# A change to a kernel

A Trainium2 kernel in raw Bass. Each change is traced through the code before it is run; then its result is given, and at the end why.

## The inputs

From the reference program:

~~~python
D_MODEL = 1024
BATCH = 1
SEQ = 256
DEPTH = 2
N_MIXERS = 4
D_FF = 2816
MEM_LEN = 256
X_HEADS = 4
X_HEAD_DIM = 128
X_WIDTH = X_HEADS * X_HEAD_DIM
POOL_WINDOWS = (2, 4, 8, 16)
POOL_GROUPS = len(POOL_WINDOWS)
POOL_GROUP_DIM = D_MODEL // POOL_GROUPS
DIFF_HEAD_DIM = 64
DIFF_HEADS = D_MODEL // (2 * DIFF_HEAD_DIM)
DIFF_QK = DIFF_HEADS * 2 * DIFF_HEAD_DIM
DIFF_V = DIFF_HEADS * 2 * DIFF_HEAD_DIM
Q_BLOCK = 128
MLSTM_HEADS = 4
MLSTM_HEAD_DIM = D_MODEL // MLSTM_HEADS
MLSTM_CONV = 4
MLSTM_CHUNK = 64
GLA_HEADS = 4
GLA_KEY_DIM = D_MODEL // 2 // GLA_HEADS
GLA_VALUE_DIM = D_MODEL // GLA_HEADS
GLA_GATE_RANK = 16
GLA_TAU = 16.0
GLA_CHUNK = 64
NORM_EPS = 1e-6
SUBLN_EPS = 1e-5
POOL_IN = D_MODEL + X_WIDTH
DIFF_IN = 2 * DIFF_QK + DIFF_V + X_WIDTH
MLSTM_IN = 4 * D_MODEL + 2 * MLSTM_HEADS + X_WIDTH
GLA_IN = 2 * GLA_HEADS * GLA_KEY_DIM + 2 * D_MODEL + GLA_GATE_RANK + X_WIDTH
MIX_OUT = D_MODEL + X_WIDTH
DEPTH_2 = 1
HEAD_DIM = 64
MOBA_HEADS = 8
def setup_inputs(seed=0):
    out = dict(first_inputs(seed))
    for name, value in second_inputs(seed + 1).items():
        if name != "x":
            out[name + "_2"] = value
    return out
def setup_inputs(seed=0):
    import zlib
    import numpy as np
    out = dict(_drawn_inputs(seed))
    spreads = {}
    factors = {'mem_norm_g': 6.435,
     'b_ada_2': 3.271,
     'norm_attn_2': 6.142,
     'norm_ffn_2': 6.134,
     'norm_final_2': 2.776}
    for name, (base, spread) in spreads.items():
        noise = np.random.default_rng([zlib.crc32(name.encode()), seed]).standard_normal(out[name].shape)
        drawn = base * np.exp(spread * noise) if base else spread * noise
        out[name] = __import__('jax').numpy.asarray(drawn.astype(out[name].dtype))
    for name, factor in factors.items():
        out[name] = (out[name] * factor).astype(out[name].dtype)
    return out
~~~

## The kernel

This version passes the check below. Parts that the changes do not touch are left out, as marked.

~~~python
import math
import concourse.bass as bass
from concourse import mybir
from contextlib import ExitStack
F32 = mybir.dt.float32
F32R = mybir.dt.float32r
I32 = mybir.dt.int32
U32 = mybir.dt.uint32
ALU = mybir.AluOpType
ACT = mybir.ActivationFunctionType
AX = mybir.AxisListType
D = 1024
T = 256
KT = D // 128
FF = 2816
FT = FF // 128
# ... lines 17 to 24 left out
def bucket_ranges():
    starts = [*range(16), 16, 23, 32, 46, 64, 91, 128, 182]
    return [(b, s, (starts[b + 1] if b + 1 < len(starts) else T)) for b, s in enumerate(starts)]
def program(nc, a, out):
# ... lines 29 to 36 left out
    ones = sb("ones", [128, 128])
    cols = sb("cols", [128, 104])
    modc = sb("modc", [128, 48])
    badac = sb("badac", [128, 48])
    silc = sb("silc", [128, KT])
    eps = sb("eps", [128, 4])
    gmod = sb("gmod", [128, 2 * KT])
    rstd = sb("rstd", [128, T])
# ... lines 45 to 53 left out
    actH = sb("actH", [128, FT, T], F32R, stage_a)
    actL = sb("actL", [128, FT, T], F32R, stage_a)
# ... lines 56 to 60 left out
    late_u = sb("late_u", [128, 2, NG, D])
    late_v = sb("late_v", [128, 2, NG, D])
    xtok = sb("xtok", [128, 2, D])
    g2d = sb("g2d", [128, KT, 128])
    g2bc = sb("g2bc", [128, D])
    htok1 = sb("htok1", [128, D])
    early_u = sb("early_u", [128, 2, NG, D])
    early_v = sb("early_v", [128, 2, NG, D])
# ... lines 69 to 78 left out
    PX = ctx.enter_context(nc.psum_tensor("PX", [128, 2, 1024], F32))
    PA = [ctx.enter_context(nc.psum_tensor(f"P{i}", [128, 512], F32)) for i in range(4)]
    PXF = PX.rearrange("p a b -> p (a b)")
    P = PA + [PX[:, i // 2, (i % 2) * 512:(i % 2) * 512 + 512] for i in range(4)]
# ... lines 83 to 85 left out
    def view(at, *shape):
# ... lines 87 to 91 left out
        return v.rearrange(f"p ({' '.join(names)}) -> p {' '.join(names)}",
                           **dict(zip(names[1:], shape[1:])))
    NT = view(0, KT, T)
    LB = view(0, 2, 4, T)
    GUP = view(0, 2, 2, T)
# ... lines 97 to 100 left out
    xin, memin, memT = view(MX, 2, D), view(MX + 2048, 2, D), view(MX + 4096, KT, T)
# ... lines 102 to 113 left out
    dQ, dK, dV = view(MX, 8, T), view(MX + 2048, 8, T), view(MX + 4096, 2, D)
# ... lines 115 to 138 left out
    tmpf = view(MX + 2048, D)
# ... lines 140 to 146 left out
    CALL_AT = {n: c + 2 for c, n in enumerate(CHOSEN)}
# ... lines 148 to 152 left out
    gfin = view(MX + 6144, D)
# ... lines 154 to 157 left out
    names = """x_landed mem_landed rows_landed rel_spread rel_landed rel_stored iden_ready const_ready x_tr x_in mem_tr mem_in
        cols_tr cols_ready silc_ready hi_ready lo_ready half_used bank_free sq_ready ss_ready std_ready
        hn_ready hh_ready hl_ready sil_ready act_hi act_lo x_ready dve_chain pool_chain ada_landed ada_sum
        ada_done mod_ready gmod_ready lam_landed lam_ready lam_exp neglam_ready inv_ready pad_ready pooled_ready pool_hi pool_lo
# ... lines 162 to 167 left out
    S = {n: sem(n) for n in names}
# ... lines 169 to 190 left out
        if kind == "cols":
            return b.rearrange("p (k n) -> p k n", k=KT)
        if kind == "pair":
            return b.rearrange("p (k g n) -> p k g n", k=KT, g=2)
        return b
    def add_rows(w, kts):
        for i in range(0, len(kts), 2):
# ... lines 198 to 204 stand in the diff
        n = sum(c[1] for c in chunks[c0:])
        phases[name] = dict(U=state["U"], C=c0, n=n, nc=len(chunks) - c0)
        state["U"] += n
    def cols_phase(name, w, starts, index=False):
        def add():
            if index:
                chunks.append(("cols", 2, [kview(w)[:, :, 3072:3328]], "index"))
# ... lines 212 to 214 left out
        phases[name]["E"] = state["E"]
        state["E"] += phases[name]["n"]
    def ffn(i, f):
        def up():
# ... lines 219 to 221 left out
        phase(f"up{i}{f}", up)
        phases[f"up{i}{f}"]["E"] = state["E"]
        state["E"] += phases[f"up{i}{f}"]["n"]
        phase(f"down{i}{f}", lambda: add_rows(a["ffn_w_down"][i, f], range(0, FT, 2)))
# ... lines 226 to 234 left out
    phases["group"]["E"] = state["E"]
    state["E"] += 4
    phase("pool_out", lambda: add_rows(a["pool_w_out"][0], [0, 2, 4, 6]))
    ffn(0, 1)
    ffn(1, 0)
    cols_phase("diff_in", a["diff_w_in"][0], [3072, 3328] + [n0 for i in range(0, 1024, 256) for n0 in (i, 1024 + i, 2048 + i)])
# ... lines 241 to 248 left out
    for c, ch in enumerate(chunks):
        half_of += [(c, h) for h in range(ch[1])]
    last_half = [max(u for u, (cc, _) in enumerate(half_of) if cc == c) for c in range(len(chunks))]
    slot_loads = []
    total = [0, 0]
    for c, ch in enumerate(chunks):
# ... lines 255 to 257 left out
    X_AFTER = {n: 4 * (i + 1) for i, n in enumerate(
        ["input", "down00", "pool_out", "down01", "down10", "diff_out", "down11", "final", "out2"])}
    ATT = dict(mem0=0, mem1=4, diff=8, moba=16, dsa=24)
    NORMS = dict(up00=(0, G_NORM, 0), mem=(1, G_MEM, 1), pool_in=(2, G_NORM + 8, 2), up01=(3, G_NORM + 16, 3),
                 up10=(4, G_NORM + 24, 4), diff_in=(5, G_NORM + 32, 5), up11=(6, G_NORM + 40, 6), final=(7, G_FIN, None),
                 in2=(8, None, 7), wq=(9, None, 8))
    def operands(name):
        if name == "pool_in":
            return actH[:, 12:12 + KT], actL[:, 12:12 + KT]
# ... lines 267 to 272 stand in the diff
        if kind in ("mem0", "mem1"):
            l = int(kind[3])
            xq = xq1 if l else xq0
            return [dict(a=ATT[kind] + h, qk=[(xq[:, h], memK[:, l, h])], v=lambda s, h=h: memV[:, l, s, h * 128:h * 128 + 128],
                         scale=128.0 ** -0.5, base=0, rows=(0, 128), tile=8 + h, bias=None, split=True) for h in range(4)]
        if kind == "diff":
            return [dict(a=ATT[kind] + h, qk=[(dQ[64 * c:64 * c + 64, h], dK[64 * c:64 * c + 64, h]) for c in range(2)],
                         v=lambda s, h=h: dV[:, s, h * 128:h * 128 + 128], scale=0.125, base=0, rows=(0, 128), tile=h,
                         bias=bias1[:, h % 2], bias_sem=(S["bias_ready"], h + 1), split=False, head=h) for h in range(8)]
# ... lines 282 to 289 stand in the diff
            return xq1[:, 2 * j:2 * j + 2]
        i, part = divmod(j - 2, 3)
        return dV[:, :, i * 256:i * 256 + 256] if part == 2 else (dQ, dK)[part][:, 2 * i:2 * i + 2]
    def dest_in2(j):
        i, part = divmod(j - 2, 3)
        if part == 2:
            return hV[:, :, i * 256:i * 256 + 256]
        return (hQ, hK)[part][:, 2 * i:2 * i + 2]
    def is_values(name, j):
        return name in ("diff_in", "in2") and j >= 2 and (j - 2) % 3 == 2
# ... lines 300 to 319 left out
    def _(sp):
# ... lines 321 to 330 left out
        def load(c):
# ... lines 332 to 334 left out
            for q, src in enumerate(parts):
# ... lines 336 to 344 left out
        def load_up(i, f):
            p = phases[f"up{i}{f}"]
            for c in range(3):
                load(p["C"] + c)
# ... lines 349 to 351 left out
            with sp.Fori(0, 4) as r:
                for j in range(2):
                    c = 3 + j
                    sp.wait_ge(S["lo_ready"], r * 4 + last_half[p["C"] + c - 2] + 1)
                    for g in range(2):
                        sp.dma_start(raw_dst_of((p["C"] + c) % 2, "pair", g),
                                     w[:, :, bass.ds(r * 512 + (g * FF + c * 256), 256)]).then_inc(raw_landed[(p["C"] + c) % 2], 16)
        for name, p in phases.items():
            if name.startswith("up"):
                load_up(int(name[2]), int(name[3]))
            else:
                for c in range(p["C"], p["C"] + p["nc"]):
# ... lines 364 to 371 left out
    def _(pool):
# ... lines 373 to 378 left out
        nc.gpsimd.memset(eps[:, 0:1], 1e-6)
        nc.gpsimd.memset(eps[:, 1:2], 1e-5)
        nc.gpsimd.memset(ones[:], 1.0).then_inc(S["const_ready"], 1)
# ... lines 382 to 419 left out
        def ada_pairs(first, n):
            with pool.Fori(0, n) as r:
                for m in range(2):
                    i = 2 * first + m
                    pool.wait_ge(S["ada_done"], r * 2 + (i - 1))
                    nc.gpsimd.tensor_tensor(small[:, 61:62], ones[:, 0:1], ones[:, 0:1], ALU.add)
# ... lines 426 to 429 left out
        pool.wait_ge(S["x_ready"], X_AFTER["pool_out"])
# ... lines 431 to 444 left out
        def bias_rows(i):
            for c in range(2):
                for t, cols_of_t in enumerate(PAIR_SUM):
# ... lines 448 to 491 left out
    def _(pe):
        mm = nc.tensor.matmul
        def product(o, wh, wl, xh, xl, first, last, skip=False):
            mm(o, wh, xh, start=first, stop=False, skip_group_check=skip)
            mm(o, wh, xl, start=False, stop=False, skip_group_check=skip)
            return mm(o, wl, xh, start=False, stop=last, skip_group_check=skip)
        def cols_half(U, u, E, e, wait_bank=True, pieces=None, between=None, name=None):
# ... lines 499 to 505 stand in the diff
            for i, (b, k) in enumerate(order):
                if i == KT and between:
                    between()
                if pieces is not None and i % 4 == 0:
                    pe.wait_ge(S["hl_ready"], 4 * pieces + k // 2 + 1)
                c = k * 256 + b * 128
                last = product(P[bank0(name) + e][:, b * 256:b * 256 + 256], WH[:, u, c:c + 128], WL[:, u, c:c + 128],
                               xh[:, k], xl[:, k], k == 0 and (b == 0 or pieces is None), k == KT - 1, pieces is not None)
            last.then_inc(S["half_used"], 1)
        def values_half(U, E, name=None):
            u, e = U % 2, bank0(name) - 4 + E % 2
            pe.wait_ge(S["lo_ready"], U + 1)
            pe.wait_ge(S["bank_free"], E - 1)
            for t in range(2):
                o = P[4 + e][:, t * 256:t * 256 + 256]
                for k in range(KT):
                    w = slice(k * 256, k * 256 + 256)
                    xh, xl = hTh[:, k, t * 128:t * 128 + 128], hTl[:, k, t * 128:t * 128 + 128]
                    mm(o, xh, WH[:, u, w], start=(k == 0), stop=False)
                    mm(o, xh, WL[:, u, w], start=False, stop=False)
                    last = mm(o, xl, WH[:, u, w], start=False, stop=(k == KT - 1))
# ... lines 527 to 543 left out
                        last = one(kk, d)
            last.then_inc(S["half_used"], 1)
        def ada(name, h):
            i = ADA.get((name, h))
            if i is None:
                return
            pe.wait_ge(S["ada_sum"], 4 * i + 4)
            if i == 8:
                pe.wait_ge(S["rcol_ready"], 1)
            if i:
                pe.wait_ge(S["mod_ready"], i)
            for j in range(4):
                last = mm(P[7][:, j:j + 1], adaS[:, i % 2, j * 128:j * 128 + 128], ones[:, 0:1], start=True, stop=True)
            last.then_inc(S["ada_done"], 1)
        def norm(name):
            n = NORMS[name][0]
            if n:
                pe.wait_ge(S["std_ready"], n)
            for q in range(4):
                pe.wait_ge(S["sq_ready"], 4 * n + q + 1)
                for k in (2 * q, 2 * q + 1):
                    last = mm(P[6][:, 0:T], ones[:], NT[:, k], start=(k == 0), stop=(k == KT - 1))
            last.then_inc(S["ss_ready"], 1)
        def split_ready(name):
            pe.wait_ge(S["hl_ready"], 4 * (NORMS[name][2] + 1))
        def first_halves(name):
            n, _, m = NORMS[name]
            U, E = phases[name]["U"], phases[name]["E"]
            def statistics():
# ... lines 573 to 581 stand in the diff
                after_first()
            p = phases[f"up{i}{f}"]
# ... lines 584 to 590 stand in the diff
                if before_down:
                    before_down(v)
                rows_half(p["U"] + v, 2 * v, v == 0, v == FT // 2 - 1)
                ada(f"down{i}{f}", v)
        def attention(units, dense):
            def scores(x, before=None):
                a = x["a"]
                both_one = before is not None and len(x["qk"]) == len(before["qk"]) == 1
# ... lines 599 to 601 left out
                if "need" in x:
                    pe.wait_ge(S["bank_free"], x["need"])
                for c, (q, k) in enumerate(x["qk"]):
                    b = x["base"] + (c if len(x["qk"]) == 2 else a % 2)
                    for t in range(2):
                        last = mm(P[b][:, t * T:t * T + T], q[:, t * 128:t * 128 + 128], k, start=True, stop=True)
# ... lines 608 to 620 left out
            def weighted(x):
# ... lines 622 to 625 left out
                for s in range(2):
                    last = mm(P[x["base"] + 3][x["rows"][0]:x["rows"][1], 0:T], x["v"](s), PTS[:, a % 2, s],
# ... lines 628 to 638 left out
        def half(name, j):
# ... lines 640 to 642 left out
            else:
                cols_half(p["U"] + j, (p["U"] + j) % 2, p["E"] + j, (p["E"] + j) % 2, name=name)
            ada(name, j)
# ... lines 646 to 655 left out
        pe.wait_ge(S["x_landed"], 16)
        rows_to_columns(xin, "x_tr")
        pe.wait_ge(S["rows_landed"], 9 * 16)
        pe.wait_ge(S["x_ready"], 1)
        nc.tensor.transpose(P[0][:, 0:97], rows1[0:97, :], ident[0:97, 0:97])
        nc.tensor.transpose(P[0][:, 128:176], rows2[0:48, :], ident[0:48, 0:48]).then_inc(S["cols_tr"], 1)
        def mem_transposes():
# ... lines 663 to 668 stand in the diff
                pe.wait_ge(S["std_ready"], 1)
                pe.wait_ge(S["sqs_ready"], NORMS["mem"][2] + 1)
                mm(P[6][:, 0:T], ones[:], NT[:, 0], start=True, stop=True).then_inc(S["ss_ready"], 1)
            if v == 0:
                pe.wait_ge(S["mem_in"], 4)
        ffn(0, 0, mem_transposes, mem_statistics)
        split_ready("mem")
        for l in range(2):
            p = phases[f"kv{l}"]
            for j in range(2):
                U, E = p["U"] + j, p["E"] + j
                cols_half(U, U % 2, E, E % 2)
# ... lines 681 to 683 left out
        pe.wait_ge(S["bank_free"], phases["pool_in"]["E"] + 2)
# ... lines 685 to 691 left out
        for g in range(4):
            U, E = p["U"] + g // 2, p["E"] + g
            pe.wait_ge(S["lo_ready"], U + 1)
            pe.wait_ge(S["bank_free"], E - 1)
            for b in range(2):
                for c in range(2):
                    w = ((g % 2) * 2 + c) * 256 + b * 128
                    last = product(P[4 + E % 2][:, b * 256:b * 256 + 256], WH[:, U % 2, w:w + 128], WL[:, U % 2, w:w + 128],
                                   hTh[:, 2 * g + c], hTl[:, 2 * g + c], c == 0, c == 1)
            last.then_inc(S["group_done" if g % 2 == 0 else "half_used"], 1)
        p = phases["pool_out"]
# ... lines 703 to 708 stand in the diff
        half("diff_in", 2)
        pe.wait_ge(S["rstd_made"], NORMS["diff_in"][2])
        pe.wait_ge(S["mod_ready"], 8)
        for t in range(2):
            last = nc.tensor.transpose(P[7][:, t * 128:t * 128 + 128], rstd[:, t * 128:t * 128 + 128], ident[:])
        last.then_inc(S["rcol_tr"], 1)
        half("diff_in", 3)
        pe.wait_ge(S["bank_free"], phases["diff_in"]["E"] + 4)
        def dense_diff(i):
            if i in DIFF_SLOTS:
                half("diff_in", DIFF_SLOTS[i])
        attention_units = heads_of("mem1") + heads_of("diff")
        for n in (6, 8, 10):
            attention_units[n]["need"] = phases["diff_in"]["E"] + 4 + 3 * (n // 2 - 2)
        attention(attention_units, dense_diff)
        p = phases["diff_out"]
# ... lines 725 to 731 stand in the diff
        rows_half(p["U"] + 1, 10, False, False)
        for v in range(4):
            pe.wait_ge(S["on_lo"], v + 1)
            rows_half(p["U"] + 2 + v, 2 * v, False, v == 3)
        ffn(1, 1)
        pe.wait_ge(S["mod_ready"], 12)
        pe.wait_ge(S["std_ready"], NORMS["final"][0])
        for q in range(4):
            for i, (b, squares) in enumerate(((6, NT), (7, NT2))):
                pe.wait_ge(S["sq_ready"], 4 * NORMS["final"][0] + 2 * q + i + 1)
                for k in (2 * q, 2 * q + 1):
                    last = mm(P[b][:, 0:T], ones[:], squares[:, k], start=(k == 0), stop=(k == KT - 1))
                if q == 3:
                    last.then_inc(S["ss_ready"], 1)
        p = phases["in2"]
        cols_half(p["U"], p["U"] % 2, p["E"], p["E"] % 2, pieces=NORMS["in2"][2], name="in2")
        U, E = p["U"] + 1, p["E"] + 1
        u, o = U % 2, P[bank0("in2") + E % 2]
        pe.wait_ge(S["lo_ready"], U + 1)
        pe.wait_ge(S["bank_free"], E - 1)
# ... lines 752 to 754 left out
        for t in range(2):
            for k in range(KT):
# ... lines 757 to 759 left out
                mm(ot, xh, WH[:, u, w], start=(k == 0), stop=False)
                mm(ot, xh, WL[:, u, w], start=False, stop=False)
                last = mm(ot, xl, WH[:, u, w], start=False, stop=(k == KT - 1))
# ... lines 763 to 765 left out
        mm(P[6][:, 0:T], ones[:], relu2[:, 0], start=True, stop=True).then_inc(S["ik_ss"], 1)
        half("in2", 3)
        pe.wait_ge(S["ik_ready"], 1)
        for t in range(2):
            for h in (0, 2, 1, 3):
                r = slice(64 * (h % 2), 64 * (h % 2) + 64)
                last = mm(P[4 + 2 * t + h % 2][:, (h // 2) * T:(h // 2) * T + T], iQ[r, h // 2, t * 128:t * 128 + 128], iK[r, :],
# ... lines 773 to 777 left out
        def pair_scores(i):
            a = ATT["moba"] + i
            pe.wait_ge(S["logits_ready"], a)
            pe.wait_ge(S["bank_free"], p["E"] + 4 + 3 * (i // 2))
            for c in range(2):
                r = slice(64 * c, 64 * c + 64)
                for t, cols_of_t in enumerate(PAIR_SUM):
                    last = mm(P[4 + c][:, cols_of_t], hQ[r, i, t * 128:t * 128 + 128], hK[r, i, 0:128 + 128 * t], start=True, stop=True)
# ... lines 786 to 796 left out
        def pair_weighted(i):
            a = ATT["moba"] + i
            pe.wait_ge(S["pt_ready"], a + 1)
            pe.wait_ge(S["bank_free"], p["E"] + 5 + 3 * (i // 2))
            for c in range(2):
                r, h = slice(64 * c, 64 * c + 64), 2 * i + c
                mm(P[7][r, T:2 * T], hV[:, 0, h * 64:h * 64 + 64], PTP[:, a % 2, c * T:c * T + T], start=True, stop=False,
                   skip_group_check=True)
                last = mm(P[7][r, T + 128:2 * T], hV[:, 1, h * 64:h * 64 + 64], PTP[:, a % 2, 2 * T + c * 128:2 * T + c * 128 + 128],
# ... lines 806 to 811 left out
        for i in range(PAIRS + 1):
# ... lines 813 to 818 left out
            if i in OUT2_SLOTS:
                if OUT2_SLOTS[i] == 0:
                    pe.wait_ge(S["bank_free"], p["E"] + 14)
# ... lines 822 to 827 left out
        for q, b in enumerate((4, 5, 7, 0)):
# ... lines 829 to 833 left out
        for n, b in enumerate((6, 7, 1, 2)):
            for k in range(4):
                last = nc.tensor.transpose(P[b][:, k * 128:k * 128 + 128],
                                           NT[:, 4 * (n % 2) + k, (n // 2) * 128:(n // 2) * 128 + 128], ident[:])
            last.then_inc(S["htok_tr"], 1)
        p = phases["wq"]
        def subkey_scores(j):
# ... lines 841 to 843 left out
            pe.wait_ge(S["bank_free"], p["E"] + j + 1)
            if j >= 2:
                pe.wait_ge(S["s_ready"], j - 1)
            for t in range(2):
                for b in range(2):
                    last = mm(P[2 + j % 2][:, t * 256 + b * 128:t * 256 + b * 128 + 128], pQ[:, j % 4, b, t * 128:t * 128 + 128],
                              skT[:, 2 * j + b], start=True, stop=True)
            last.then_inc(S["sk_scores"], 1)
        def experts(n, r=0):
# ... lines 853 to 857 left out
            for i in range(NG):
                if last_group:
                    pe.wait_ge(last_landed[i], 16)
                for q in range(2):
                    last = mm(P[2 * t + q][:], diag[:, n % 2, i], rows_v(n)[:, i, q * 512:q * 512 + 512],
# ... lines 863 to 872 left out
        for j in range(8):
            U, E = p["U"] + j, p["E"] + j
            cols_half(U, U % 2, E, E % 2, pieces=None if j else NORMS["wq"][2],
                      between=(lambda: subkey_scores(0)) if j == 1 else None)
# ... lines 877 to 882 left out
        pe.wait_ge(S["bank_free"], p["E"] + p["n"])
# ... lines 884 to 888 left out
        for k in range(KT):
            last = mm(P[4 + k // 4][:, (k % 4) * 128:(k % 4) * 128 + 128], ones[:], g2d[:, k], start=True, stop=True)
# ... lines 891 to 899 left out
    def _(act):
        copy = ACT.Copy
        def split(U):
            if U >= len(half_of):
                return
            c, h = half_of[U]
            kind = chunks[c][0]
            if U >= 2:
                act.wait_ge(S["half_used"], U - 1)
            act.wait_ge(raw_landed[c % 2], slot_loads[c])
            if kind == "group":
                nc.scalar.activation(WH[:, U % 2, 0:1024], WR[:, c % 2, h * 1024:h * 1024 + 1024], copy).then_inc(S["hi_ready"], 1)
            else:
                nc.scalar.activation(split_view(WH, U % 2, kind), raw(c % 2, kind, h), copy).then_inc(S["hi_ready"], 1)
# ... lines 914 to 918 left out
        def norm(name, src, ready, base, between=None):
            n, _, m = NORMS[name]
            for q in range(4):
                act.wait_ge(S[ready], base + q + 1)
                nc.scalar.activation(NT[:, 2 * q:2 * q + 2], src[:, 2 * q:2 * q + 2], ACT.Square).then_inc(S["sq_ready"], 1)
            act.wait_ge(S["ss_ready"], n + 1)
            nc.scalar.activation(rstd[:], P[6][:, 0:T], ACT.Sqrt, bias=eps[:, 0:1], scale=1.0 / D).then_inc(S["std_ready"], 1)
            if m is None:
                return
            if between:
                between()
            act.wait_ge(S["half_used"], phases[name]["U"])
            for q in range(4):
                act.wait_ge(S["hn_ready"], 4 * HN[name] + q + 1)
                nc.scalar.activation(hTh[:, 2 * q:2 * q + 2], NT[:, 2 * q:2 * q + 2], copy).then_inc(S["hh_ready"], 1)
        def late_norm(name, base):
            n, gain, m = NORMS[name]
            xh = operands(name)[0]
            for q in range(4):
                act.wait_ge(S["x_ready"], base + q + 1)
                for k in (2 * q, 2 * q + 1):
                    last = nc.scalar.activation(xh[:, k], xT[:, k], copy, scale=cols[:, gain + k:gain + k + 1])
                last.then_inc(S["hh_ready"], 1)
                if q == 0 and name == "up00":
                    split(0)
            split(phases["kv0" if name == "pool_in" else name]["U"] + 1)
            for q in range(4):
                nc.scalar.activation(NT[:, 2 * q:2 * q + 2], xT[:, 2 * q:2 * q + 2], ACT.Square).then_inc(S["sq_ready"], 1)
# ... lines 947 to 953 stand in the diff
                act.wait_ge(S["prod_ready"], s - 1)
            nc.scalar.activation(SIL[:, j % 2], GUP[:, j % 2, 0], ACT.Silu).then_inc(S["sil_ready"], 1)
        def hi_act(s, j, tile):
            act.wait_ge(S["prod_ready"], s)
            nc.scalar.activation(tile, PRD[:, j % 2], copy).then_inc(S["act_hi"], 1)
        def ffn(i, f, base, first=None, between=None):
            late_norm(f"up{i}{f}", base)
            if first:
                first()
            p = phases[f"up{i}{f}"]
            U, E, s0 = p["U"], p["E"], FT * (2 * i + f)
            def step(j):
                split(U + j + 2)
                if j == 0:
                    late_std(f"up{i}{f}")
# ... lines 969 to 973 left out
            if between:
                between(-1)
# ... lines 976 to 983 left out
            p = phases[f"down{i}{f}"]
            for v in range(p["n"] - (f"down{i}{f}" != "down11")):
                split(p["U"] + v + 2)
                if between:
                    between(v)
        def attention(units, dense):
            def exps(x):
                a, n = x["a"], 2 * len(x["qk"])
                act.wait_ge(S["neg_max"], a + 1)
                for j in range(n):
                    last = nc.scalar.activation(LB[:, a % 2, j], LB[:, a % 2, j], ACT.Exp, bias=nmax(a, j), scale=1.0,
                                                accum_out=rsum(a, j))
                last.then_inc(S["exp_done"], 1)
            def normalise(x):
                a = x["a"]
                act.wait_ge(S["rsum_ready"], a + 1)
                for t in range(2):
                    last = nc.scalar.activation(LB[:, a % 2, t], LB[:, a % 2, t], copy, scale=rinv(a, t))
# ... lines 1002 to 1030 left out
        def mem_norm(v):
# ... lines 1032 to 1035 left out
            if v == 0:
                act.wait_ge(S["prod_ready"], FT)
                for q in range(4):
                    act.wait_ge(S["mem_in"], q + 1)
                    nc.scalar.activation(NT[:, 2 * q:2 * q + 2], memT[:, 2 * q:2 * q + 2], ACT.Square).then_inc(S["sq_ready"], 1)
            if v == 4:
                late_std("mem")
            if v == 6:
                act.wait_ge(S["half_used"], phases["down00"]["U"])
                for q in range(4):
                    act.wait_ge(S["hn_ready"], 4 * HN["mem"] + q + 1)
                    nc.scalar.activation(hTh[:, 2 * q:2 * q + 2], NT[:, 2 * q:2 * q + 2], copy).then_inc(S["hh_ready"], 1)
        ffn(0, 0, 0, silu_c, mem_norm)
        act.wait_ge(S["hl_ready"], 8)
        late_norm("pool_in", X_AFTER["down00"] - 4)
# ... lines 1051 to 1068 left out
        for j in range(2):
            for g in (2 * j, 2 * j + 1):
                if g % 2:
                    split(p["U"] + j + 2)
                act.wait_ge(S["bank_free"], p["E"] + g + 1)
                nc.scalar.activation(actH[:, 2 * g:2 * g + 2], ptmp[:, 2 * g:2 * g + 2], copy).then_inc(S["mix_hi"], 1)
        p = phases["pool_out"]
        for v in range(p["n"] - 1):
            split(p["U"] + v + 2)
        ffn(0, 1, X_AFTER["pool_out"] - 4)
        ffn(1, 0, X_AFTER["down01"] - 4)
        act.wait_ge(S["lam_ready"], 1)
        nc.scalar.activation(small[:, 2:4], small[:, 0:2], ACT.Exp).then_inc(S["lam_exp"], 1)
        late_norm("diff_in", X_AFTER["down10"] - 4)
        p = phases["diff_in"]
        for j in range(4):
            split(p["U"] + j + 2)
            if j == 0:
                late_std("diff_in")
        def dense_diff(i):
            if i in DIFF_SLOTS:
                split(phases["diff_in"]["U"] + DIFF_SLOTS[i] + 2)
# ... lines 1091 to 1095 left out
        for q in range(4):
            act.wait_ge(S["oss_ready"], q + 1)
            nc.scalar.activation(M[:, MX + 2048 + 512 * q:MX + 2560 + 512 * q], P[4 + q][:], ACT.Sqrt, bias=eps[:, 1:2],
                                 scale=1.0 / 128).then_inc(S["ostd_ready"], 1)
# ... lines 1100 to 1107 left out
        for q in range(4):
            act.wait_ge(S["x_ready"], X_AFTER["down11"] - 4 + q + 1)
            nc.scalar.activation(NT[:, 2 * q:2 * q + 2], xT[:, 2 * q:2 * q + 2], ACT.Square).then_inc(S["sq_ready"], 1)
            for k in (2 * q, 2 * q + 1):
                last = nc.scalar.activation(NT2[:, k], xT[:, k], ACT.Square, scale=cols[:, G_FIN + k:G_FIN + k + 1])
# ... lines 1113 to 1115 left out
        nc.scalar.activation(rstd2, rstd2, ACT.Sqrt, bias=eps[:, 0:1], scale=1.0 / D).then_inc(S["std_ready"], 1)
        for q in range(4):
            act.wait_ge(S["hn_ready"], 4 * HN["in2"] + q + 1)
            for k in (2 * q, 2 * q + 1):
                last = nc.scalar.activation(hTh[:, k], NT[:, k], ACT.Identity, bias=modc[:, k:k + 1], scale=1.0)
# ... lines 1121 to 1124 left out
        act.wait_ge(S["bank_free"], p["E"] + 2)
# ... lines 1126 to 1128 left out
        nc.scalar.activation(rstd[:], P[6][:, 0:T], ACT.Sqrt, bias=eps[:, 0:1], scale=1.0 / 128).then_inc(S["ik_std"], 1)
# ... lines 1130 to 1137 left out
        def pair_exps(i):
            a = ATT["moba"] + i
            act.wait_ge(S["neg_max"], a + 1)
            for t, cols_of_t in enumerate(PAIR_SUM):
                for c in range(2):
                    x = LBP[:, a % 2, c, cols_of_t]
                    last = nc.scalar.activation(x, x, ACT.Exp, bias=nmax(a, 2 * t + c), scale=1.0, accum_out=rsum(a, 2 * t + c))
            last.then_inc(S["exp_done"], 1)
        def pair_normalise(i):
            a = ATT["moba"] + i
            act.wait_ge(S["rsum_ready"], a + 1)
            for t, cols_of_t in enumerate(PAIR_SUM):
                for c in range(2):
                    x = LBP[:, a % 2, c, cols_of_t]
                    last = nc.scalar.activation(x, x, copy, scale=rinv(a, 2 * t + c))
# ... lines 1153 to 1178 left out
        def peer_tiles():
            for q, b in enumerate((4, 5, 7, 0)):
# ... lines 1181 to 1183 left out
        for n, b in enumerate((1, 2)):
# ... lines 1185 to 1197 left out
        def experts(n, r=0):
# ... lines 1199 to 1206 left out
            for i in range(NG):
                last = nc.scalar.activation(diag[:, g, i], ident[:], copy, scale=coef8[:, g, i:i + 1])
# ... lines 1209 to 1224 left out
        for k in range(KT):
            last = nc.scalar.activation(g2d[:, k], ident[:], copy, scale=modc[:, 40 + k:41 + k])
# ... lines 1227 to 1235 left out
        def variance(t):
# ... lines 1237 to 1239 left out
            nc.scalar.activation(small[:, 46 + t:47 + t], small[:, 44 + t:45 + t], ACT.Sqrt, bias=eps[:, 0:1], scale=1.0 / D)\
# ... lines 1241 to 1252 left out
    def _(dve):
        chain = Chain(dve, S["dve_chain"])
        tt, ts, stt = nc.vector.tensor_tensor, nc.vector.tensor_scalar, nc.vector.scalar_tensor_tensor
        def split(U):
            if U >= len(half_of):
                return
            c, h = half_of[U]
            kind = chunks[c][0]
            dve.wait_ge(S["hi_ready"], U + 1)
            if kind == "group":
                tt(WL[:, U % 2, 0:1024], WR[:, c % 2, h * 1024:h * 1024 + 1024], WH[:, U % 2, 0:1024].bitcast(F32), ALU.subtract)\
                    .then_inc(S["lo_ready"], 1)
            else:
                tt(split_view(WL, U % 2, kind), raw(c % 2, kind, h), split_view(WH, U % 2, kind).bitcast(F32), ALU.subtract)\
                    .then_inc(S["lo_ready"], 1)
        def split_loop(U, r):
            c, h = half_of[U]
            dve.wait_ge(S["hi_ready"], r * 4 + (U + 1))
            tt(split_view(WL, U % 2, "pair"), raw(c % 2, "pair", h), split_view(WH, U % 2, "pair").bitcast(F32), ALU.subtract)\
                .then_inc(S["lo_ready"], 1)
        def norm(name, src, gain, shift=None):
            n, _, m = NORMS[name]
            dve.wait_ge(S["std_ready"], n + 1)
            chain(nc.vector.reciprocal(rstd[:], rstd[:]))
            step = []
            for q in range(5):
                for k in (2 * q, 2 * q + 1):
                    if q < 4:
                        last = stt(NT[:, k], src[:, k], gain(k), rstd[:], ALU.mult, ALU.mult)
# ... lines 1282 to 1288 left out
                if shift is not None and q:
                    dve.wait_ge(S["dve_chain"], step[q - 1])
                    for k in (2 * q - 2, 2 * q - 1):
                        last = ts(NT[:, k], NT[:, k], shift(k), None, ALU.add)
                    last.then_inc(S["hn_ready"], 1)
            for q in range(4):
                dve.wait_ge(S["hh_ready"], 4 * m + q + 1)
                tt(hTl[:, 2 * q:2 * q + 2], NT[:, 2 * q:2 * q + 2], hTh[:, 2 * q:2 * q + 2].bitcast(F32), ALU.subtract)\
# ... lines 1297 to 1306 left out
        def late_rstd(name):
            dve.wait_ge(S["std_ready"], NORMS[name][0] + 1)
            nc.vector.reciprocal(rstd[:], rstd[:]).then_inc(S["rstd_made"], 1)
            dve.wait_ge(S["rstd_made"], max(NORMS[name][2], 1))
        def post_scaled(U, E, dst):
            dve.wait_ge(S["half_used"], U + 1)
            tt(dst, P[4 + E % 2][:].rearrange("p (a b) -> p a b", a=2), rstd[:].unsqueeze(1).broadcast_to([128, 2, T]), ALU.mult)\
                .then_inc(S["bank_free"], 1)
        def post_values(U, E, dst):
# ... lines 1316 to 1318 left out
            last.then_inc(S["bank_free"], 1)
        def post_copy(U, E, dst, bank=4):
            dve.wait_ge(S["half_used"], U + 1)
            nc.vector.tensor_copy(dst, P[bank + E % 2][:].rearrange("p (a b) -> p a b", a=2)).then_inc(S["bank_free"], 1)
        def ada(name, h):
            i = ADA.get((name, h))
            if i is not None:
                dve.wait_ge(S["ada_done"], i + 1)
                tt(modc[:, 4 * i:4 * i + 4], P[7][:, 0:4], badac[:, 4 * i:4 * i + 4], ALU.add).then_inc(S["mod_ready"], 1)
        def sum_squares(name):
            dve.wait_ge(S["sq_ready"], 4 * NORMS[name][0] + 4)
            chain(tt(NT[:, 0:4], NT[:, 0:4], NT[:, 4:8], ALU.add))
            chain(tt(NT[:, 0:2], NT[:, 0:2], NT[:, 2:4], ALU.add))
            tt(NT[:, 0], NT[:, 0], NT[:, 1], ALU.add).then_inc(S["sqs_ready"], 1)
        updates = []
        def add_update(U, gain, after=None):
# ... lines 1335 to 1354 left out
            split(U + 1)
            if after:
                sum_squares(after)
        def ffn(i, f, after=None, between=None):
            p = phases[f"up{i}{f}"]
            U, E, s0 = p["U"], p["E"], FT * (2 * i + f)
            def normalised(u, e, s, j):
                dve.wait_ge(S["half_used"], u + 1)
# ... lines 1363 to 1369 stand in the diff
                dve.wait_ge(S["sil_ready"], s + 1)
                if j:
                    dve.wait_ge(S["act_lo"], s)
                tt(PRD[:, j % 2], SIL[:, j % 2], GUP[:, j % 2, 1], ALU.mult).then_inc(S["prod_ready"], 1)
            def lo_act(s, j, lo, hitile):
                dve.wait_ge(S["act_hi"], s + 1)
                tt(lo, PRD[:, j % 2], hitile.bitcast(F32), ALU.subtract).then_inc(S["act_lo"], 1)
            def step(j):
                if j == 0:
                    split(U + 2)
                    late_rstd(f"up{i}{f}")
# ... lines 1381 to 1400 left out
            p = phases[f"down{i}{f}"]
            for v in range(p["n"]):
                if v < p["n"] - 2:
                    split(p["U"] + v + 2)
                ada(f"down{i}{f}", v)
                if between:
                    between(v)
            add_update(p["U"] + p["n"], 0.5, after)
        def mix_lo(g):
            dve.wait_ge(S["mix_hi"], g + 1)
            tt(actL[:, 2 * g:2 * g + 2], ptmp[:, 2 * g:2 * g + 2], actH[:, 2 * g:2 * g + 2].bitcast(F32), ALU.subtract)\
# ... lines 1412 to 1430 left out
        def choose(t, h):
            wide = [128, 16, 16]
            nc.vector.tensor_copy(i16f[:, 2 * h:2 * h + 2], i16[:, 2 * h:2 * h + 2])
            chain(tt(cand[:, h], v16[:, 2 * h].unsqueeze(2).broadcast_to(wide), v16[:, 2 * h + 1].unsqueeze(1).broadcast_to(wide), ALU.add))
# ... lines 1435 to 1439 left out
            tt(gate[:, t, h], gs[:, h], gs[:, h, 0:1].broadcast_to([128, 16]), ALU.subtract).then_inc(S["gdiff_ready"], 1)
# ... lines 1441 to 1446 left out
            for q in range(2):
                chain(tt(hot, pf[:, q].unsqueeze(2).broadcast_to(wide), iota16.unsqueeze(1).broadcast_to(wide), ALU.is_equal))
                chain(tt(hot, hot, i16f[:, 2 * h + q].unsqueeze(1).broadcast_to(wide), ALU.mult))
# ... lines 1450 to 1459 left out
        def attention(units, dense):
            def logits(x):
# ... lines 1462 to 1465 left out
                if x["bias"] is not None:
                    dve.wait_ge(*x["bias_sem"])
                for c in range(n):
                    o = LB[:, a % 2, 2 * c:2 * c + 2]
                    i = P[x["base"] + (c if n == 2 else a % 2)][:].rearrange("p (a b) -> p a b", a=2)
                    if x["bias"] is None:
                        last = ts(o, i, x["scale"], None, ALU.mult)
                    else:
                        last = stt(o, i, x["scale"], x["bias"], ALU.mult, ALU.add)
# ... lines 1475 to 1493 left out
            def result(x):
# ... lines 1495 to 1501 left out
                tt(actL[r0:r1, x["tile"]], P[x["base"] + 3][r0:r1, 0:T], actH[r0:r1, x["tile"]].bitcast(F32), ALU.subtract)\
# ... lines 1503 to 1508 left out
                    logits(units[i + 1])
                if i < len(units) and len(units[i]["qk"]) == 2:
                    diffs(units[i])
                if i >= 2:
                    result(units[i - 2])
                dense(i)
        for q in range(4):
# ... lines 1516 to 1522 stand in the diff
        split(0)
        for q in range(1, 4):
            late_lo("up00", q)
        split(1)
        sum_squares("up00")
        def window_counts(v):
            if v == 0:
# ... lines 1530 to 1533 left out
        def mem_norm(v):
            if v == 1:
                sum_squares("mem")
            if v == 5:
                dve.wait_ge(S["std_ready"], NORMS["mem"][0] + 1)
                chain(nc.vector.reciprocal(rstd[:], rstd[:]))
                for k in range(KT):
                    last = stt(NT[:, k], memT[:, k], cols[:, G_MEM + k:G_MEM + k + 1], rstd[:], ALU.mult, ALU.mult)
                    if k % 2:
                        last.then_inc(S["hn_ready"], 1)
            if v == 7:
                for q in range(4):
                    dve.wait_ge(S["hh_ready"], 4 * NORMS["mem"][2] + q + 1)
                    tt(hTl[:, 2 * q:2 * q + 2], NT[:, 2 * q:2 * q + 2], hTh[:, 2 * q:2 * q + 2].bitcast(F32), ALU.subtract)\
# ... lines 1548 to 1563 left out
        def dense_pool(i):
# ... lines 1565 to 1569 left out
            dve.wait_ge(S["bank_free"], p["E"] + j + 1)
            src, w = uT[:, 2 * g:2 * g + 2], 1
            for s in range(g + 1):
                dst = wa if s % 2 == 0 else wb
                chain(tt(dst[:, :, 16:], src[:, :, 16:], src[:, :, 16 - w:PADW - w], ALU.add))
# ... lines 1575 to 1577 left out
            chain(tt(pg, src[:, :, 16:], iv, ALU.mult))
            tt(pg, pg, uT[:, 2 * g:2 * g + 2, 16:], ALU.subtract).then_inc(S["pooled_ready"], 1)
        attention(heads_of("mem0"), dense_pool)
        for g in range(4):
            dve.wait_ge(S["pool_hi"], g + 1)
            tt(hTl[:, 2 * g:2 * g + 2], ptmp[:, 2 * g:2 * g + 2], hTh[:, 2 * g:2 * g + 2].bitcast(F32), ALU.subtract)\
# ... lines 1584 to 1588 left out
        for g in range(4):
            if g % 2:
                split(p["U"] + g // 2 + 2)
                dve.wait_ge(S["half_used"], p["U"] + g // 2 + 1)
            else:
                dve.wait_ge(S["group_done"], g // 2 + 1)
            for b in range(2):
                k = 2 * g + b
                last = ts(ptmp[:, k], P[4 + (p["E"] + g) % 2][:, b * T:b * T + T], cols[:, G_POOL + k:G_POOL + k + 1], None, ALU.mult)
            last.then_inc(S["bank_free"], 1)
            if g:
# ... lines 1600 to 1607 stand in the diff
        lw = lamw.rearrange("p (a b) n -> p a b n", a=2)
        chain(tt(lamp, lw[:, :, 0], lw[:, :, 1], ALU.mult))
        nc.vector.tensor_reduce(small[:, 0:2], lamp, AX.X, ALU.add).then_inc(S["lam_ready"], 1)
        ffn(1, 0, "diff_in")
        dve.wait_ge(S["lam_exp"], 1)
        chain(tt(small[:, 4:5], small[:, 3:4], small[:, 2:3], ALU.subtract))
        chain(ts(small[:, 5:6], small[:, 4:5], -LAM_INIT, None, ALU.add))
        chain(ts(cols[:, 97:98], cols[:, G_DIFF:G_DIFF + 1], 1.0 - LAM_INIT, None, ALU.mult))
        p = phases["diff_in"]
        def half_diff(j):
            p = phases["diff_in"]
            split(p["U"] + j + 2)
            if j == 0:
                late_rstd("diff_in")
# ... lines 1622 to 1627 left out
            (post_values if is_values("diff_in", j) else post_scaled)(p["U"] + j, p["E"] + j, dest_diff(j))
            ada("diff_in", j)
# ... lines 1630 to 1634 left out
        for q in range(4):
# ... lines 1636 to 1641 left out
            tt(actL[:, 2 * q:2 * q + 2], dQ[:, 2 * q:2 * q + 2], actH[:, 2 * q:2 * q + 2].bitcast(F32), ALU.subtract)\
# ... lines 1643 to 1648 left out
        dve.wait_ge(S["std_ready"], NORMS["final"][0] + 1)
        chain(nc.vector.reciprocal(rstd[:], rstd[:]))
        dve.wait_ge(S["ss_ready"], NORMS["in2"][0] + 1)
        chain(tt(rstd2, P[7][:, 0:T], rstd[:], ALU.mult))
        tt(rstd2, rstd2, rstd[:], ALU.mult).then_inc(S["m2_ready"], 1)
        dve.wait_ge(S["mod_ready"], 12)
        for j, (g, sc) in enumerate(((G_ATT, 8), (G_FFN, 32))):
            last = stt(gmod[:, 8 * j:8 * j + 8], modc[:, sc:sc + 8], 1.0, cols[:, g:g + 8], ALU.add, ALU.mult)
        chain(last)
        chain(tt(gmod[:, 0:KT], gmod[:, 0:KT], cols[:, G_FIN:G_FIN + KT], ALU.mult))
        dve.wait_ge(S["std_ready"], NORMS["in2"][0] + 1)
        chain(nc.vector.reciprocal(rstd2, rstd2))
        chain(tt(rstd2, rstd2, rstd[:], ALU.mult))
        for k in range(KT):
            last = stt(NT[:, k], xT[:, k], gmod[:, k:k + 1], rstd2, ALU.mult, ALU.mult)
            if k % 2:
                last.then_inc(S["hn_ready"], 1)
        for q in range(4):
            dve.wait_ge(S["hh_ready"], 4 * NORMS["in2"][2] + q + 1)
            for k in (2 * q, 2 * q + 1):
                last = stt(hTl[:, k], NT[:, k], modc[:, k:k + 1], hTh[:, k].bitcast(F32), ALU.add, ALU.subtract)
            last.then_inc(S["hl_ready"], 1)
        for k in range(KT):
            last = stt(xT[:, k], xT[:, k], cols[:, G_FIN + k:G_FIN + k + 1], rstd[:], ALU.mult, ALU.mult)
# ... lines 1673 to 1683 left out
        nc.vector.tensor_copy(ikraw[:, 0:T + 8], P[bank0("in2") + (p["E"] + 1) % 2][:, 0:T + 8]).then_inc(S["bank_free"], 1)
# ... lines 1685 to 1687 left out
        chain(nc.vector.reciprocal(rstd[:], rstd[:]))
        tt(iK, ikraw[:, 0:T], rstd[:], ALU.mult).then_inc(S["ik_ready"], 1)
        half_in2(3)
        for t in range(2):
            for i, h in enumerate((0, 2, 1, 3)):
# ... lines 1693 to 1716 left out
        def pair_logits(i):
# ... lines 1718 to 1727 left out
            for t, cols_of_t in enumerate(PAIR_SUM):
# ... lines 1729 to 1734 left out
        def pair_result(i):
            dve.wait_ge(S["o_hi"], 8 + i + 1)
            tt(actL[:, i], P[7][:, T:2 * T], actH[:, i].bitcast(F32), ALU.subtract).then_inc(S["o_ready"], 1)
# ... lines 1738 to 1756 left out
        def experts(n, r=0):
# ... lines 1758 to 1761 left out
            for i in range(NG):
                last = nc.vector.tensor_tensor_reduce(out=u[:, i], in0=u[:, i], in1=HTOK[n // GROUPS], scale=1.0, scalar=0.0,
# ... lines 1764 to 1769 left out
            tt(coef8[:, g], gel8[:, g], gt, ALU.mult).then_inc(S["coef_ready"], 1)
# ... lines 1771 to 1796 left out
        def add_experts(t):
# ... lines 1798 to 1800 left out
            for q in range(2):
                last = tt(tmpf[:, q * 512:q * 512 + 512], P[2 * t + q][:], g2bc[:, q * 512:q * 512 + 512], ALU.mult)
            chain(last)
            tt(xtok[:, t], xtok[:, t], tmpf, ALU.add).then_inc(S["xf_ready"], 1)
# ... lines 1805 to 1833 left out
def kernel(**inputs):
# ... lines 1835 to 1843 left out
    out = nc.dram_tensor("out_0", (1, T, D), F32, kind="ExternalOutput").ap()
# ... lines 1845 to 1847 left out
~~~

## The check

Each version is built for the chip and then run in the instruction-level simulator with its race detector on. The run must end, and the outputs must be finite and agree with the reference within bounds. A version can fail by a data race, a semaphore race, a deadlock, NaN or inf, wrong values, a read of memory that it has not written, or a refusal by the build. The simulator fills memory that was never written with NaN and refuses most reads of bytes that still belong to an earlier tile. The race detector takes semaphore waits and drains, with what follows from them, as order. Queue order serves between TensorE's matmuls and transposes, except in the row-tile case below; on another engine it does not order a compute instruction's write after an earlier compute instruction's read, whatever the distance. It also counts as data races, when nothing orders them, two engines on one PSUM bank and 32-partition quadrant, reads included; two matmuls from different row tiles of one tiling mode into one bank and quadrant; and two Pool instructions in which different Q7 cores both read or both write the same 16 partitions, the cores being counted from each operand's start partition. A wait on an engine's compute instruction covers its earlier compute instructions. Most reads of SBUF or PSUM bytes last written under another tensor's name are refused, padding included.

## Change 1, to the kernel above

~~~diff
--- before.py
+++ after.py
@@ -198,7 +198,7 @@
             parts = [kview(w)[:, k:k + 2, :] for k in kts[i:i + 2]]
             chunks.append(("rows", len(parts), parts, None))
     phases = {}
-    state = dict(U=0, C=0, E=0)
+    state = dict(U=0, C=0, E=4)
     def phase(name, add):
         c0 = len(chunks)
         add()
@@ -267,6 +267,10 @@
         return hTh, hTl
     def bank0(name):
         return 0 if name == "in2" else 4
+    def banks(name):
+        return 4 if name and name.startswith("up") else 2
+    def stat_bank(name):
+        return P[3] if name.startswith("up") else P[6]
     HN = dict(mem=0, in2=1, wq=2)
     LAM_INIT = 0.8 - 0.6 * math.exp(-0.3 * 1)
     def heads_of(kind):
@@ -282,8 +286,8 @@
     PAIRS = 8
     PAIR_SUM = [slice(0, 128), slice(128, W2)]
     ADA = {}
-    for i, (name, h) in enumerate([("down00", 5), ("down00", 9), ("down01", 0), ("down01", 4), ("down01", 8), ("down10", 0),
-                                   ("down10", 4), ("down10", 8), ("diff_in", 10), ("down11", 0), ("down11", 1), ("down11", 9)]):
+    for i, (name, h) in enumerate([("down00", 5), ("down00", 9), ("pool_out", 0), ("pool_out", 2), ("down01", 0), ("down01", 4),
+                                   ("down10", 0), ("down10", 4), ("diff_in", 10), ("diff_in", 12), ("down11", 0), ("down11", 4)]):
         ADA[(name, h)] = i
     def dest_diff(j):
         if j < 2:
@@ -499,7 +503,7 @@
             xh, xl = operands(name)
             pe.wait_ge(S["lo_ready"], U + 1)
             if wait_bank:
-                pe.wait_ge(S["bank_free"], E - 1)
+                pe.wait_ge(S["bank_free"], E + 1 - banks(name))
             order = [(b, k) for b in range(2) for k in range(KT)]
             if pieces is not None:
                 order = [(b, k) for k in range(KT) for b in range(2)]
@@ -573,9 +577,12 @@
                 if n:
                     pe.wait_ge(S["std_ready"], n)
                 pe.wait_ge(S["sqs_ready"], m + 1)
-                mm(P[6][:, 0:T], ones[:], NT[:, 0], start=True, stop=True).then_inc(S["ss_ready"], 1)
-            cols_half(U, U % 2, E, E % 2, wait_bank=E >= 2, pieces=m, name=name)
-            cols_half(U + 1, (U + 1) % 2, E + 1, (E + 1) % 2, wait_bank=E >= 2, between=statistics, name=name)
+                mm(stat_bank(name)[:, 0:T], ones[:], NT[:, 0], start=True, stop=True).then_inc(S["ss_ready"], 1)
+            wide = banks(name) == 4
+            cols_half(U, U % 2, E, E % banks(name), pieces=m, name=name)
+            cols_half(U + 1, (U + 1) % 2, E + 1, (E + 1) % banks(name), between=None if wide else statistics, name=name)
+            if wide:
+                statistics()
         def ffn(i, f, after_first=None, before_down=None):
             first_halves(f"up{i}{f}")
             if after_first:
@@ -584,7 +591,7 @@
             U, E = p["U"], p["E"]
             with pe.Fori(0, 5) as r:
                 for j in range(2, 6):
-                    cols_half(r * 4 + (U + j), (U + j) % 2, r * 4 + (E + j), (E + j) % 2)
+                    cols_half(r * 4 + (U + j), (U + j) % 2, r * 4 + (E + j), (E + j) % 4, name=f"up{i}{f}")
             p = phases[f"down{i}{f}"]
             for v in range(p["n"]):
                 pe.wait_ge(S["act_lo"], FT * (2 * i + f) + 2 * v + 2)
@@ -663,6 +670,7 @@
             pe.wait_ge(S["mem_landed"], 16)
             pe.wait_ge(S["x_ready"], 4)
             pe.wait_ge(S["cols_ready"], 1)
+            pe.wait_ge(S["std_ready"], 1)
             rows_to_columns(memin, "mem_tr")
         def mem_statistics(v):
             if v == 4:
@@ -703,6 +711,7 @@
         for v in range(4):
             pe.wait_ge(S["mix_lo"], v + 1)
             rows_half(p["U"] + v, 2 * v, False, v == 3)
+            ada("pool_out", v)
         ffn(0, 1)
         ffn(1, 0)
         first_halves("diff_in")
@@ -725,7 +734,7 @@
         pe.wait_ge(S["o_ready"], ATT["moba"])
         rows_half(p["U"], 8, True, False)
         pe.wait_ge(S["osq_ready"], 1)
-        pe.wait_ge(S["mod_ready"], 9)
+        pe.wait_ge(S["mod_ready"], 10)
         pe.wait_ge(S["bank_free"], phases["diff_in"]["E"] + 14)
         for q in range(4):
             mm(P[4 + q][:], ones[:], M[:, 512 * q:512 * q + 512], start=True, stop=True).then_inc(S["oss_ready"], 1)
@@ -947,7 +956,8 @@
         def late_std(name):
             n = NORMS[name][0]
             act.wait_ge(S["ss_ready"], n + 1)
-            nc.scalar.activation(rstd[:], P[6][:, 0:T], ACT.Sqrt, bias=eps[:, 0:1], scale=1.0 / D).then_inc(S["std_ready"], 1)
+            nc.scalar.activation(rstd[:], stat_bank(name)[:, 0:T], ACT.Sqrt, bias=eps[:, 0:1], scale=1.0 / D)\
+                .then_inc(S["std_ready"], 1)
         def gate_silu(E, s, j):
             act.wait_ge(S["bank_free"], E + 1)
             if j >= 2:
@@ -1363,7 +1373,7 @@
                 if j >= 2:
                     dve.wait_ge(S["sil_ready"], s - 1)
                     dve.wait_ge(S["prod_ready"], s - 1)
-                tt(GUP[:, j % 2], P[4 + (E + j) % 2][:].rearrange("p (a b) -> p a b", a=2),
+                tt(GUP[:, j % 2], P[4 + (E + j) % 4][:].rearrange("p (a b) -> p a b", a=2),
                    rstd[:].unsqueeze(1).broadcast_to([128, 2, T]), ALU.mult).then_inc(S["bank_free"], 1)
             def product(e, s, j):
                 dve.wait_ge(S["bank_free"], e + 1)
@@ -1516,7 +1526,7 @@
             dve.wait_ge(S["x_tr"], q + 1)
             nc.vector.tensor_copy(xT[:, 2 * q:2 * q + 2].rearrange("p a b -> p (a b)"), P[q][:]).then_inc(S["x_ready"], 1)
         dve.wait_ge(S["cols_tr"], 1)
-        nc.vector.tensor_copy(badac[:], P[0][:, 128:176])
+        nc.vector.tensor_copy(badac[:], P[0][:, 128:176]).then_inc(S["bank_free"], 4)
         nc.vector.tensor_copy(cols[:, 0:97], P[0][:, 0:97]).then_inc(S["cols_ready"], 1)
         dve.wait_ge(S["cols_ready"], 1)
         late_lo("up00", 0)
@@ -1600,8 +1610,10 @@
                 mix_lo(g - 1)
         mix_lo(3)
         p = phases["pool_out"]
-        for v in range(p["n"] - 2):
-            split(p["U"] + v + 2)
+        for v in range(p["n"] - 1):
+            if v < p["n"] - 2:
+                split(p["U"] + v + 2)
+            ada("pool_out", v)
         add_update(p["U"] + p["n"], 1.0, "up01")
         ffn(0, 1, "up10")
         dve.wait_ge(S["lam_landed"], 16)
~~~

### Trace

1. The diff, hunk by hunk.
 - `state` starts with E=4 instead of 0, so every evacuation number E rises by 4.
 - New `banks(name)` (4 for "up…", else 2) and `stat_bank(name)` (`P[3]` for "up…", else `P[6]`).
 - `ADA` is renumbered: slots at pool_out 0 and 2, down01 0 and 4, down10 0 and 4, diff_in 10 and 12, down11 0 and 4.
 - `cols_half` waits `bank_free >= E + 1 - banks(name)`.
 - `first_halves`: statistics go to `stat_bank`, after both halves when wide; `wait_bank` is dropped.
 - `ffn` on PE: the loop uses bank index `(E + j) % 4` and passes a name.
 - `mem_transposes` gains a wait on `std_ready >= 1`.
 - PE pool_out gains `ada`; the diff_out wait becomes `mod_ready >= 10`.
 - ACT `late_std` reads `stat_bank(name)`.
 - DVE `normalised` reads `P[4 + (E + j) % 4]`.
 - The DVE `badac` copy increments `bank_free` by 4.
 - DVE pool_out loops to `n-1` and calls `ada`.

2. E base against `bank_free`. Each evacuation adds 1, and the `badac` copy adds 4 before any of them, so evacuation E completes at count E+1. The first up00 half has E=4 and waits `bank_free >= 4+1-4 = 1`, which the +4 satisfies in one step. The second has E=5 and waits for 2. Halves 2 and 3 (E=6, 7) wait for 3 and 4, also met by the +4. Half 4 (E=8) waits for 5, the evacuation of E=4. The reuse distance of four matches.

3. Bank selection. `cols_half` writes `P[bank0(name) + e]` with `bank0=4` and e in 0..3, so P[4]..P[7]. In `with pe.Fori(0, 5)`, `E` is given `r * 4 + (E + j)` on the wait side and `e` is `(E + j) % 4` for the bank, and four per trip keeps that constant. DVE uses `(E + j) % 4` with j the phase-relative index. Its printed call in `normalised(u, e, s, j)` uses E from the closure, and the loop body is left out; with period 4 it agrees. For non-up names, e stays `% 2`; E rises by 4, so parity is unchanged.

4. Does `cols_half` receive its new name? `operands(name)` returns an alternate operand for "pool_in", and omitted lines may treat others. The loop formerly passed no name. `first_halves` passes "up00" for the same phase, so the operand is the same one late_norm writes, `operands(name)[0]`. The printed fallback is `return hTh, hTl`. For up names both halves of the phase now resolve equally, as the first halves already did for the same tensor.

5. Does bank P[7] or P[6] still have another user in up phases? `norm`'s `P[6]` is replaced by `P[3]` for up names. `ada` writes `P[7][:, 0:4]` in down and other phases. Before the next up half writes P[7], the DVE read of ada must be ordered. up00: E=4 goes to P[4], E=5 to P[5], then P[6], P[7]. The start of every up phase depends on E mod 4. FT=22 halves per up phase. up00 E=4..25; kv0 and kv1 take four each, 26..33; pool_in and group follow; the omitted count does not matter to the DVE/PE agreement, since both use E.

6. ada reads against later P[7] writes. With pool_out, ada 2 and 3 come at v=0 and v=2; DVE's `ada` raises `mod_ready` before `add_update`. up01's first halves need `x_ready` from that update through `hl_ready`, and DVE executes the ada read before those updates, so a wait on DVE's later increments covers it. down01 ada 4, 5 and down10 ada 6, 7 are likewise before the add_update that feeds the next phase. down00's slots 0, 1 at h=5, 9 precede kv0, which uses P[4], P[5].

7. ada in the same bank while up halves are still being read. down01 v=0 waits `act_lo >= FT*(2i+f)+2`, i.e. two tiles finished. At that point the last up halves may still sit in P[7] with DVE reading `P[4 + (E + j) % 4]`. PE's ada matmul `mm(P[7][:, j:j + 1], …, start=True)` waits `ada_sum`, `mod_ready` and, through v=0, `act_lo` of tile 1 only. Does anything force the final up evacuations first? `rows_half(p["U"] + v, …)` needs `lo_ready` for half U+v, split by DVE. For v=0 the down half is U_up+22. DVE issues split of the up phase at a lead of two: `split(U + 2)` in step 0, so split(U+22) belongs to step 20, and split(U+23) to step 21. ACT's `split(U)` waits `half_used >= U - 1`, so split(U+22) follows PE's half U+20, not its evacuation.

8. Concretely at down01 v=0: PE passes `lo_ready >= U+23`. DVE's step 20 does split(U+22) around `normalised` of half 20; the exact order of steps 20 and 21 is in omitted lines 1381 to 1400. Half 21's evacuation may come after. Which bank does half 21 use? It is `P[4 + (E + 21) % 4]`.

9. E for up01: up00 4..25, kv 26..33 (four each), pool_in n: D_MODEL + X_WIDTH = 1536 columns in 256s is 6, giving 34..39; group `state["E"] += 4`: 40..43; up01 E=44. If the omitted order holds, `(44+21) % 4 = 1`, P[5]; half 20 is P[4], 19 is P[7], 18 is P[6]. up10: E=66, half 21 is `87 % 4 = 3`, P[7]; half 20 is P[6].

10. So down10 v=0 (ada 6) writes P[7] with start=True. Half 21's results must be evacuated by DVE first. rows_half at v=0 writes output banks from a set in omitted lines 527 to 543; `X_AFTER` and eight x tiles of T columns need four banks, four `P[0..3]` with two tiles each. Thus P[7] is not guarded there by rows_half. The ada follows in PE order after rows_half v=0, whose `lo_ready >= U_down+1`.

11. Could `ada_sum` or `mod_ready` cover it? `mod_ready >= 6` is from down01. `ada_sum` is Pool work, gated by `ada_done`. Neither touches the up10 evacuations. The one candidate is `lo_ready`: DVE issues split(U+22) and must have completed it. In the old code, step 0 performs `split(U + 2)` at its head, before the evacuation, so the analogous step 20 performs split(U+22) before `normalised` 20 unless the omitted body differs. In that order lo_ready for U+22 does not cover evacuation 21. However `act_lo` for v=0 is only tile 1.

12. In the old ADA list, ("down10", 0) was also present, but then P[7] was unused by up halves. The new author moved slots yet kept v=0. For down00 the slots are 5 and 9: act_lo >= 12 and 20, still not final by that wait, but split(p["U"]+5) comes in DVE's down loop at v=3, after all up steps on DVE, so `lo_ready` for v=5 covers every evacuation.

13. For v=0, half U+22's split is issued inside the up steps, so coverage fails if it precedes evacuation 21. Does DVE lag? PE's half 21 itself finishes just before rows_half v=0 in queue order; ACT's split(U+22) waits only half 20. Rows_half v=0 has 2 k-tiles by 8 outputs by 3 matmuls of 256 columns, about 5 µs, so DVE usually evacuates half 21 in time, but the detector demands order. The DVE `mod_ready` increment of index 6 itself comes after this ada matmul, so it is no help either. The skill page on PSUM makes a TensorE write against a VectorE read of one bank and quadrant a collision.

14. Does the tail of the up phase guarantee it? Lines 1381 to 1400 are left out, with `lo_act` and `product` lagged by a software pipeline, so the last split may be issued before or after its evacuation. In the loop, `split_loop(U, r)` for half j+2 likely heads each step as at step 0. Then split(U+23) at step 21 precedes evacuation 21, and even lo_ready of v=1 does not cover it.

15. Other places. `mem_transposes` waits `std_ready >= 1` because `P[3]` carries statistics; ACT's read then precedes the transposes. up01 statistics in P[3] follow the pool_out results: `sqs_ready` comes after add_update on DVE, which covers reads of P[3]. The diff_out wait 10 fits ADA slots 8 and 9, at 10 and 12. DVE `ada("pool_out", v)` covers v=0 and 2 since n=4 gives range(3). `wait_bank` with first diff_in halves now waits E-1, fine. The `then_inc(..., 4)` on a compute instruction is an increment of a fresh semaphore.

16. Weighing. Numbering, distance and bank indices agree between engines. The riskiest access is `ada("down10", 0)` on P[7] against DVE's read of half 21 of up10, which no printed wait orders; a wait in the omitted lines could close it. A PSUM race is the forecast.

Verdict before the run: it fails with a data race (chance of passing: 42 in 100).

### Result

The version failed with a data race.

~~~text
PsumBankConflict: PSUM bank conflict (core 0): PE WRITE(PX) and the earlier DVE READ(PX) both use PSUM bank 3, partitions 0-31, and nothing orders them: the earlier instruction is DVE instruction #466 and engine PE is only synchronized with DVE instructions through #465.
Prior Instruction I-13879 : DVE TensorTensor wait:S[prod_ready]>=64 out=[dt.float32@M_set+512:[[11776, 128], [1, 512]]] in=[dt.float32@PX_set+1536:[[2048, 128], [1, 512]], dt.float32@rstd_set:[[256, 128], [0, 2], [1, 256]]] op=AluOpType.mult  update:S[bank_free]++1
Current Instruction I-6181 :  PE Matmult wait:S[mod_ready]>=6 out=[dt.float32@PX_set+1536:[[2048, 128], [1, 1]]] in=[dt.float32@ones_set:[[128, 128], [1, 1]], dt.float32@adaS_set:[[1024, 128], [1, 128]]] start_tensor_calc=True stop_tensor_calc=True tile_size=(128, 128) tile_position=(0, 0) 
~~~

## Trying a fix

Step 10 found this fault. The PE line waits `mod_ready>=6`, ada 6 at down10 v=0; the DVE line's `prod_ready>=64` is s-1 with s=44+21, half 21 of up10, E=87. `PX_set+1536` is `P[7]` in both. Up11's half 21, E=123, has the same slip.

~~~diff
--- before.py
+++ after.py
@@ -552,4 +552,7 @@
             if i is None:
                 return
+            if name.startswith("down"):
+                up = phases["up" + name[4:]]
+                pe.wait_ge(S["bank_free"], up["E"] + up["n"])
             pe.wait_ge(S["ada_sum"], 4 * i + 4)
             if i == 8:
~~~

Evacuation E completes at count E+1, so the wait is for 88 in down10 and 124 in down11, exactly after half 21's read of `P[7]`. These evacuations need nothing from the later ada matmuls, so the wait should not deadlock. The remaining risk is the renumbered ada work after down10, such as diff_in 12, whose Pool order stands in left-out lines and which the stopped run may not have reached. Chance of passing: 77 in 100.

The patched version passed the check.

The patched version passed, so ordering ada behind the up phase's last evacuation removes the reported race; it was not run on a chip. The patch cures the fault and keeps the four-bank rotation. It adds order that down00 and down01 likely do not need. The numbers E=87, E=123, 88 and 124 rest on left-out evacuation counts. No run tested the down11 wait alone.

## Why change 1 failed

The rule that decides the case is the check's: two engines on one PSUM bank and 32-partition quadrant need an order, reads included.

In the earlier kernel ("down10", 0) stood too, but up halves used only P[4] and P[5], so P[7] held no up result. The four-bank rotation removed that protection.

A chip could be harmed: the Trainium skill's page "PSUM — Partial Sum Buffer" says a TensorE write meeting a VectorE read in one bank and quadrant raises `PSUM_COLLISION`, and nothing stops ada from overwriting columns 0 to 3 before the read. Whether they overlap in time is not run.

The trace in hindsight. The forecast was right, for the right cause. Steps 9 and 10 decided it.

Step 5 is false in saying that `norm`'s `P[6]` is replaced: the diff leaves `norm` as it is and moves the statistics of `first_halves` and the read in `late_std`.

Step 15 is false in "an increment of a fresh semaphore": `bank_free` is already in use, and `post_copy` and others raise it by 1.

Step 9's E=44 and 66 rest on four kv evacuations per layer, with lines 681 to 683 left out; the message confirms only that half 21 lands on P[7].

Steps 10, 11 and 14 guessed at left-out lines. Coverage through #465, directly before the read, likely contradicts step 11's "before `normalised` 20" and, with it, step 14's split(U+23) ahead of evacuation 21. Step 13's timing is not run.

The trace missed one place: up10's 22 halves and diff_in's 14 add 36, so up11 starts at the same E mod 4 as up10, and ("down11", 0) is likely exposed alike. The patched version's wait covers it.

To carry over. When a bank rotation is widened over banks that other matmuls also write, take for each shared bank the last turn of each phase that lands on it, and find the wait that orders its read before the next foreign write; a wait on work issued ahead of that read does not.
